# A change to a kernel

A Trainium2 kernel in raw Bass. Each change is traced through the code before it is run; then its result is given, and at the end why.

## The inputs

From the reference program:

~~~python
D_MODEL = 1024
BATCH = 1
SEQ = 256
DEPTH = 1
DEC_BATCH = 8
DEC_SEQ = 1
PAST_LEN = 2048
PAGE_SIZE = 128
A_HEADS = 8
QK_NOPE = 64
QK_ROPE = 32
V_DIM = 64
Q_LORA = 384
KV_LORA = 256
ROPE_BASE = 10000.0
Q_BLOCK = 128
ATTN_SCALE = (QK_NOPE + QK_ROPE) ** -0.5
S_HEADS = 16
S_HEAD_DIM = 64
D_INNER = S_HEADS * S_HEAD_DIM
S_GROUPS = 2
D_STATE = 128
CONV_W = 4
CONV_CH = D_INNER + 2 * S_GROUPS * D_STATE
CHUNK = 128
N_EXPERTS = 64
TOP_K = 6
N_EXP_GROUPS = 8
TOPK_GROUPS = 4
F_EXPERT = 256
F_SHARED = 256
ROUTE_SCALE = 2.5
EPS = 1e-6
IN_SPLITS = (Q_LORA, KV_LORA, QK_ROPE, D_INNER, CONV_CH, S_HEADS, D_MODEL, D_MODEL)
D_IN = Q_LORA + KV_LORA + QK_ROPE + D_INNER + CONV_CH + S_HEADS + 2 * D_MODEL
kernel_name = 'hybrid_mla_ssd_moe_step'
~~~

The reference program's inputs, by name, type and shape:

~~~text
x_prompt: float32 [1, 256, 1024]
x_sample: float32 [8, 1, 1024]
cache_ckv: float32 [1, 160, 128, 256]
cache_kpe: float32 [1, 160, 128, 32]
state_conv: float32 [1, 8, 3, 1536]
state_ssm: float32 [1, 8, 16, 64, 128]
page_table: int32 [8, 16]
c_prompt: float32 [1, 1024]
c_sample: float32 [8, 1024]
w_ada: float32 [1, 1024, 6144]
b_ada: float32 [1, 6144]
g_pre_mix: float32 [1, 1024]
g_post_mix: float32 [1, 1024]
g_pre_ffn: float32 [1, 1024]
g_post_ffn: float32 [1, 1024]
w_in: float32 [1, 1024, 5296]
g_q_a: float32 [1, 384]
w_q_b: float32 [1, 384, 768]
g_kv_a: float32 [1, 256]
w_uk: float32 [1, 256, 8, 64]
w_uv: float32 [1, 256, 8, 64]
w_o_attn: float32 [1, 512, 1024]
conv_w: float32 [1, 4, 1536]
conv_b: float32 [1, 1536]
dt_bias: float32 [1, 16]
a_log: float32 [1, 16]
d_skip: float32 [1, 16]
g_ssd: float32 [1, 1024]
w_o_ssd: float32 [1, 1024, 1024]
w_out: float32 [1, 1024, 1024]
w_router: float32 [1, 1024, 64]
b_router: float32 [1, 64]
w_gate_e: float32 [1, 64, 1024, 256]
w_up_e: float32 [1, 64, 1024, 256]
w_down_e: float32 [1, 64, 256, 1024]
w_gate_s: float32 [1, 1024, 256]
w_up_s: float32 [1, 1024, 256]
w_down_s: float32 [1, 256, 1024]
~~~

## The kernel

This version passes the check below. Parts that the changes do not touch are left out, as marked.

~~~python
from contextlib import ExitStack
import numpy as np
import concourse.bass as bass
from concourse import mybir
F32 = mybir.dt.float32
I32 = mybir.dt.int32
U32 = mybir.dt.uint32
ALU = mybir.AluOpType
ACT = mybir.ActivationFunctionType
AX = mybir.AxisListType
P = 128
D = 1024
KD = D // P
TP, TS = 256, 8
T = TP + TS
ROWS = 1 + TS
NH, NOPE, ROPE, VD = 8, 64, 32, 64
QH = NOPE + ROPE
QL, KVL = 384, 256
SCALE = QH ** -0.5
# ... lines 21 to 35 left out
SH, SP_, NS, SG = 16, 64, 128, 2
DI = SH * SP_
# ... lines 38 to 42 left out
NE, TOPK, NG, TOPG, FE = 64, 6, 8, 4, 256
EPG = NE // NG
ROUTE = 2.5
EPS = 1e-6
BIG = 1e30
NT = 3
TILE_ROWS = (128, 128, 8)
LB = 64
HB = LB // 2
# ... lines 52 to 58 left out
AT_ROWS = HI - 4 * 4 * D
AT_X = AT_ROWS - 4 * 2 * D
# ... lines 61 to 64 left out
EW = GU + 2 * D
# ... lines 66 to 88 left out
for _name, _n in (("ident", P), ("ones", P), ("causal_t", P), ("before", P), ("mask", P), ("cos", T), ("sin", T),
                  ("eps", 1), ("valid", NT), ("later", NBLK - NE),
                  ("count", MAXOVER), ("same_head", NH), ("code", NT), ("parity", 2), ("pair", NE // 2)):
# ... lines 92 to 99 stand in the diff
            return stack.enter_context(nc.semaphore(name))
        def sb(name, shape, dt=F32, stack=top):
            return stack.enter_context(nc.sbuf_tensor(name, shape, dt))
        bank = top.enter_context(nc.psum_tensor("bank", [P, 8, 512], F32))
# ... lines 104 to 115 left out
        row_of = place("row_of", [P, 4, D], AT_ROWS)
        x_rows = place("x_rows", [P, 2, D], AT_X)
# ... lines 118 to 129 left out
        def pcol(name, lo=0, n=None):
# ... lines 131 to 135 left out
        ident, ones, eps = ccol("ident"), ccol("ones"), ccol("eps")
# ... lines 137 to 145 left out
        def link(ins):
            order["dve"] += 1
            ins.then_inc(dve_order, 1)
            nc.vector.wait_ge(dve_order, order["dve"])
        def store(eng, dst, src):
            eng.dma_start(dst, src).then_inc(stored, 16)
# ... lines 152 to 165 left out
        def act_square(n, src, tiles, at=0):
            nc.scalar.activation(sq[:, at:at + tiles, :], src, ACT.Square).then_inc(squares_ready, 1)
        def pe_norm(n, tiles, b, at=0):
# ... lines 169 to 172 left out
        def act_root(n, dim, b):
# ... lines 174 to 176 left out
            nc.scalar.activation(root[:, :], bank[:, b, 0:T], ACT.Sqrt, bias=eps, scale=1.0 / dim).then_inc(root_ready, 1)
# ... lines 178 to 203 left out
        with ExitStack() as mix:
# ... lines 205 to 234 left out
            with ExitStack() as ph:
# ... lines 236 to 307 left out
                with nc.Block() as block:
# ... lines 309 to 439 left out
                    def _(act):
# ... lines 441 to 446 left out
                        act.activation(w2[:, :], w1[:, :], ACT.Exp, scale=-1.0).then_inc(exp_dt, 1)
# ... lines 448 to 454 left out
                        for t, (kind, i) in enumerate(tiles[n_dve:]):
                            act.wait_ge(win_done, n_dve + t + 1)
                            dst = {"z": gate_z, "ga": gate_a, "gb": gate_b}[kind]
# ... lines 458 to 463 left out
            with att_in:
# ... lines 465 to 501 left out
                with ExitStack() as ph:
# ... lines 503 to 515 left out
                    HH = NH // 2
# ... lines 517 to 523 left out
                    with nc.Block() as block:
# ... lines 525 to 538 left out
                        def _(act):
# ... lines 540 to 546 left out
                            def off_part(half):
                                act.wait_ge(s_done, half + 1)
                                act.copy(s[:, half * HH:(half + 1) * HH, P:2 * P], pair_scores(half)[:, :, 0:P]).then_inc(off_ready, 1)
                            def exps(half):
                                act.wait_ge(max_ready1, half + 1)
                                for hd in range(half * HH, (half + 1) * HH):
                                    act.activation(s[:, hd, 0:P], s[:, hd, 0:P], ACT.Exp, bias=mx[:, hd, 0:1], scale=SCALE,
                                                   accum_out=sm[:, hd, 0:1])
                                    ins = act.activation(s[:, hd, P:], s[:, hd, P:], ACT.Exp, bias=mx[:, hd, 1:2], scale=SCALE,
                                                         accum_out=sm[:, hd, 1:2])
# ... lines 557 to 565 left out
                        def _(pe):
# ... lines 567 to 589 left out
                            for half in range(2):
                                pe.wait_ge(k_took, (half + 1) * HH)
# ... lines 592 to 611 left out
                            def turn_probs(half):
                                pe.wait_ge(prob_ready, half + 1)
# ... lines 614 to 642 left out
                        def _(dve):
# ... lines 644 to 652 left out
                            def largest(half):
                                hs = slice(half * HH, (half + 1) * HH)
                                dve.wait_ge(s_done, half + 1)
                                link(dve.tensor_tensor(s[:, hs, 0:P], own_scores(half), mask, ALU.add))
                                dve.tensor_reduce(mx[:, hs, 0], s[:, hs, 0:P], AX.X, ALU.max)
                                dve.wait_ge(off_ready, half + 1)
                                link(dve.tensor_tensor(s[:, hs, 2 * P:], pair_scores(half)[:, :, P:], mask, ALU.add))
                                link(dve.tensor_reduce(mx[:, hs, 1], s[:, hs, P:], AX.X, ALU.max))
                                dve.tensor_scalar(mx[:, hs, :], mx[:, hs, :], -SCALE, None, ALU.mult).then_inc(max_ready1, 1)
                            def normalise(half):
                                hs = slice(half * HH, (half + 1) * HH)
                                dve.wait_ge(exp_done, half + 1)
# ... lines 665 to 689 left out
                with ExitStack() as ph:
# ... lines 691 to 726 left out
                    with nc.Block() as block:
# ... lines 728 to 735 left out
                        def _(pe):
# ... lines 737 to 807 left out
                            pe.transpose(bank[0:TS, 0, P:2 * P], total[:, :], ident).then_inc(stats_done, 1)
                            weigh(TS - 1)
                            pe.wait_ge(new_ready, 1)
                            pe.transpose(bank[:, 2, 0:TS], wfull[:, :, :].rearrange("p g h -> p (g h)"), ident[0:TS, 0:TS]).then_inc(wt_done, 1)
# ... lines 812 to 841 left out
                        def _(act):
                            for b in range(TS):
# ... lines 844 to 847 left out
                                act.activation(prob[b % 2][:, :], bank[:, 4 + b % 2, :], ACT.Exp, bias=neg_max[:, b:b + 1],
                                               scale=SCALE, accum_out=total[:, b:b + 1]).then_inc(exp5, 1)
# ... lines 850 to 855 left out
                        def _(dve):
# ... lines 857 to 899 left out
                            dve.tensor_tensor(wn[:, :, 0:NH], ex5[:, 4:5, :].to_broadcast([TS, TS, NH]),
                                              ident[0:TS, 0:TS].unsqueeze(2).to_broadcast([TS, TS, NH]), ALU.mult).then_inc(new_ready, 1)
# ... lines 902 to 929 left out
            with ExitStack() as ph:
                NC, HG = TP // CH, SH // SG
# ... lines 932 to 970 left out
                with nc.Block() as block:
# ... lines 972 to 987 left out
                    def _(pe):
                        def outers(pair):
                            pe.wait_ge(xs_took, 1)
                            pe.wait_ge(bm_ready, 1)
                            if pair:
                                pe.wait_ge(st_ready, 2 * pair)
# ... lines 994 to 1053 left out
                        pe.transpose(bank[0:4 * KD, 0, P:2 * P], vec[:, :, :].rearrange("p a k -> p (a k)"), ident).then_inc(tm_done, 1)
# ... lines 1055 to 1098 left out
                    def _(act):
# ... lines 1100 to 1118 left out
                        def prompt_squares(g):
                            act.wait_ge(gated, g + 1)
                            act.activation(squares[g], o_ssd[:, 4 * g:4 * g + 4, 0:TP], ACT.Square).then_inc(squares_ready, 1)
# ... lines 1122 to 1142 left out
                    def _(dve):
# ... lines 1144 to 1161 left out
                        def weigh_state(g):
                            hs = slice(g * HG, (g + 1) * HG)
# ... lines 1164 to 1167 left out
                        def weigh_out(g):
                            hs = slice(g * HG, (g + 1) * HG)
# ... lines 1170 to 1175 left out
                        def final_state(g):
                            hs = slice(g * HG, (g + 1) * HG)
# ... lines 1178 to 1181 left out
                            dve.tensor_tensor(hf[:, hs, :], hf[:, hs, :], got[1], ALU.add).then_inc(h_ready6, 1)
# ... lines 1183 to 1260 left out
            with ExitStack() as ph:
# ... lines 1262 to 1266 left out
                with nc.Block() as block:
# ... lines 1268 to 1271 left out
                    def _(sp):
# ... lines 1273 to 1275 left out
                        sp.dma_start(x_rows[:, :, :], io["x_rows"]).then_inc(rows_loaded, 16)
                        sp.wait_ge(vec_stored, 16)
                        sp.dma_start(row_of[:, :, :].rearrange("p a d -> p (a d)"), vec_rows.to_broadcast([P, 4 * D])).then_inc(rows_loaded, 16)
# ... lines 1279 to 1309 left out
                    def _(act):
                        act.activation(out_sq, out_sq, ACT.Square).then_inc(squares_s, 1)
                        act.wait_ge(sums_s, 1)
                        act.activation(roots[:, :, TP:T], bank[:, 6, 0:SG * TS].rearrange("p (g b) -> p g b", g=SG), ACT.Sqrt, bias=eps,
                                       scale=1.0 / (DI // SG)).then_inc(rooted_s, 1)
# ... lines 1315 to 1347 left out
        choice_rows = nc.dram_tensor("choice_rows", [T * TOPK, D], F32, kind="Internal").ap()
        with ExitStack() as moe:
# ... lines 1350 to 1357 left out
            tok_f = sb("tok_f", [P, NE // 2], stack=moe)
            hs = sb("hs", [P, 2, T], stack=moe)
# ... lines 1360 to 1364 left out
            slot_b = sb("slot_b", [P, EW], stack=moe)
            xg = [sb(f"xg{i}", [P, D], stack=moe) for i in range(2)]
# ... lines 1367 to 1396 left out
            with ExitStack() as ph:
# ... lines 1398 to 1408 left out
                notg = sb("notg", [P, NT, NG], stack=ph)
                one_c = sb("one_c", [P, NE], stack=ph)
                key = sb("key", [P, NT, NE], stack=ph)
                listed_f = sb("listed_f", [P, 2 * HB], stack=ph)
                listed_p = sb("listed_p", [P, 2 * HB, 2], stack=ph)
# ... lines 1414 to 1419 left out
                dummy = sb("spare", [P, 1], stack=ph)
# ... lines 1421 to 1427 stand in the diff
                ss_ready, rooted, x1_ready, h2_ready, tr_done, tr_took, srow_done, srow_took = (
# ... lines 1429 to 1434 left out
                with nc.Block() as block:
                    @block.sync
                    def _(sp):
                        sp.dma_start(w_r[:, :, :], io["w_units"][U_SDN, :, 2 * D:2 * D + KD * NE].rearrange("p (k e) -> p k e", k=KD)
                                     ).then_inc(w_r_in, 16)
# ... lines 1440 to 1451 left out
                    @block.gpsimd
# ... lines 1453 to 1458 stand in the diff
                        pool.dma_start(tok_rows[TP:T, :], rows_s[:, :]).then_inc(rows_stored, 16)
                        pool.wait_ge(h2_ready, 2)
# ... lines 1461 to 1466 stand in the diff
                    @block.tensor
                    def _(pe):
# ... lines 1469 to 1513 left out
                        pe.wait_ge(w_r_in, 16)
# ... lines 1515 to 1534 left out
                        pe.transpose(bank[0:NE, 5, 256 + P:256 + P + TS], key[0:TS, 1, :], ident[0:TS, 0:TS]).then_inc(key_done, 1)
# ... lines 1536 to 1539 left out
                        pe.matmul(bank[NE:2 * NE, 4, 0:P], key[:, 2, :], ident, start=True, stop=True).then_inc(key_done, 1)
# ... lines 1541 to 1550 left out
                    def _(act):
                        def square(i, src):
                            act.activation(junk, src, ACT.Square, accum_out=ss[:, i:i + 1]).then_inc(ss_ready, 1)
                            act.wait_ge(ss_ready, i + 1)
                            act.activation(rt[:, i:i + 1], ss[:, i:i + 1], ACT.Sqrt, bias=eps, scale=1.0 / D).then_inc(rooted, 1)
                        def sample_root(n):
                            act.wait_ge(s_summed, n + 1)
                            act.activation(root_s[:, :], sum_s[:, :], ACT.Sqrt, bias=eps, scale=1.0 / D).then_inc(s_rooted, 1)
# ... lines 1559 to 1562 left out
                        act.activation(sqs[:, :, :].rearrange("p k t -> p (k t)"), bank[:, 5, 0:KD * TS], ACT.Square).then_inc(sqs_ready, 1)
# ... lines 1564 to 1569 left out
                        act.activation(sqs[:, :, :], x1_s[:, :, :], ACT.Square).then_inc(sqs_ready, 1)
# ... lines 1571 to 1592 left out
                    def _(dve):
# ... lines 1594 to 1599 left out
                        def residual(j):
# ... lines 1601 to 1604 left out
                            dve.tensor_tensor(x_rows[:, j, :], h2[:, j, :], x_rows[:, j, :], ALU.add).then_inc(x1_ready, 1)
                            dve.wait_ge(x1_ready, j + 1)
                        def modulate(j):
# ... lines 1608 to 1611 left out
                            dve.tensor_tensor(h2[:, j, :], h2[:, j, :], row_of[:, 2, :], ALU.add).then_inc(h2_ready, 1)
# ... lines 1613 to 1616 left out
                        def sample_scale(n, src, gain_s, plus, dst, done):
# ... lines 1618 to 1621 left out
                            dve.tensor_tensor(dst, tmp_s[:, :, :], plus, ALU.add).then_inc(done, 1)
# ... lines 1623 to 1702 left out
            with ExitStack() as ph:
                NPAIR, NYO = NE // 2, 2
# ... lines 1705 to 1710 left out
                yo = [flat_sq[:, i * D:(i + 1) * D] for i in range(NYO)]
                wgt = sb("wgt", [P, NT, NE], stack=ph)
                e2 = sb("e2", [TS, NE], stack=ph)
                need = sb("need", [P, NT], stack=ph)
                cnt = sb("cnt", [1, NE], stack=ph)
                comb = sb("comb", [P, NCOMB], stack=ph)
# ... lines 1717 to 1723 stand in the diff
                wcol = sb("wcol", [P, NT, 1], stack=ph)
                w_sd = sb("w_sd", [P, 2, D], stack=ph)
                blocks = sb("blocks", [1, MAXOVER], I32, stack=ph)
                owners = sb("owners", [1, MAXOVER], I32, stack=ph)
# ... lines 1728 to 1734 stand in the diff
                assert nc.sbuf_base <= AT_SAMP
                pick = halves[0:1, 0:MAXOVER * (NBLK - NE)].rearrange("p (n b) -> p n b", n=MAXOVER)
                spare = slot_b[:, 0:2 * D].bitcast(I32)
                tab2_e, tab2_g = spare[0:LB, 0:NBLK - NE], spare[0:LB, NBLK - NE:2 * (NBLK - NE)]
                tab2_s = spare[0:LB, 2 * (NBLK - NE):3 * (NBLK - NE)]
# ... lines 1740 to 1753 stand in the diff
                ht_done, ht_ready, y_ready = sem("ht_done", ph), sem("ht_ready", ph), sem("y_ready", ph)
                comb_done, wgt_ready, wrow_done, w_ready = (sem("comb_done", ph), sem("wgt_ready", ph), sem("wrow_done", ph),
                                                            sem("w_ready", ph))
                cnt_done, over_ready, w6_ready, spread_done, wc_ready = (sem("cnt_done", ph), sem("over_ready", ph), sem("w6_ready", ph),
                                                                         sem("spread_done", ph), sem("wc_ready", ph))
# ... lines 1759 to 1765 left out
                taken2, dve_order2 = sem("taken2", ph), sem("dve_order2", ph)
# ... lines 1767 to 1772 stand in the diff
                def overflow(eng):
                    eng.wait_ge(over_ready, 1)
                    return eng.value_load(over[0:1, 0:1], min_val=0, max_val=MAXOVER)
                with nc.Block() as block:
                    @block.sync
                    def _(sp):
                        sp.dma_start(comb[:, :], io["comb"]).then_inc(comb_in, 16)
                        for e in range(NE):
# ... lines 1781 to 1786 left out
                            if e == SHARED_AT - 4:
                                sp.dma_start(w_sd[:, :, :], io["w_units"][U_SDN, :, 0:2 * D].rearrange("p (k c) -> p k c", k=2)
                                             ).then_inc(w_sd_in, 16)
                        more = overflow(sp)
                        with sp.If(more > 0):
                            sp.wait_ge(listed, 1)
                            with sp.Fori(0, more) as n:
                                e = sp.value_load(owners[0:1, bass.ds(n, 1)], min_val=0, max_val=NE - 1)
                                sp.dma_start(gu_at[0], io["w_e"][bass.ds(e, 1)].rearrange("a p c -> (a p) c")[:, 0:GU]).then_inc(w_in2, 16)
                                sp.dma_start(dn_at[0], io["w_e"][bass.ds(e, 1)].rearrange("a p c -> (a p) c")[:, GU:EW]).then_inc(w_in2, 16)
# ... lines 1797 to 1803 stand in the diff
                        sp.wait_ge(y_done, 3)
                        store(sp, io["y"][TP:T, :], y_s)
                        sp.wait_ge(stored, n_stored[0])
                    @block.gpsimd
                    def _(pool):
                        def scatter_samples(q):
                            pool.wait_ge(y_ready, 2 * q + 2)
                            pool.indirect_dma_start(choice_rows,
                                                    bass.IndirectOffsetOnAxis(ap=tab_s[:, q:q + 1].bitcast(U32), axis=0),
                                                    yo[q % NYO][0:LB, :], None, bounds_check=T * TOPK - 1,
                                                    oob_is_err=False).then_inc(y_out[q % NYO], 16)
                        for q in range(NPAIR):
                            if q + AHEAD < NPAIR:
                                gather(pool, q + AHEAD)
                            if q >= 2:
                                scatter_samples(q - 2)
# ... lines 1820 to 1828 stand in the diff
                                blk = pool.value_load(blocks[0:1, bass.ds(n, 1)], min_val=0, max_val=NBLK - NE - 1)
                                e = pool.value_load(owners[0:1, bass.ds(n, 1)], min_val=0, max_val=NE - 1)
                                pool.tensor_copy(gi[:, :], tab2_g[:, bass.ds(blk, 1)]).then_inc(idx2, 1)
                                pool.tensor_copy(si[:, :], tab2_s[0:HB, bass.ds(blk, 1)]).then_inc(idx2, 1)
                                pool.tensor_copy(ti[:, :], tok2[:, bass.ds(blk, 1)]).then_inc(idx2, 1)
                                pool.tensor_copy(wcol[:, :, :], wgt[:, :, bass.ds(e, 1)]).then_inc(idx2, 1)
                                pool.wait_ge(idx2, 4 * n + 4)
                                pool.sem_inc(pool_order, 1)
                                pool.indirect_dma_start(xg[0][0:LB, :], None, tok_rows,
# ... lines 1838 to 1850 left out
                    def _(pe):
                        def turn_half(q, h):
                            pe.wait_ge(x_in[q % AHEAD], 16 * (q // AHEAD + 1))
                            if 2 * q + h:
                                pe.wait_ge(xt_ready, 2 * q + h)
                            for i in range(KD // 2):
                                k = KD // 2 * h + i
                                mm = pe.transpose(bank[:, 5, i * P:(i + 1) * P], xg[q % AHEAD][:, k * P:(k + 1) * P], ident)
                            mm.then_inc(xt_done, 1)
                        def down_half(q, h, b):
# ... lines 1861 to 1867 stand in the diff
                                    for l in range(2):
                                        lo = l * LB + e % 2 * HB
                                        mm = pe.matmul(bank[lo:lo + HB, b, :], ht[e % 4][:, k, l * HB:(l + 1) * HB],
                                                       dn_w[e % SLOTS][:, k, h * 512:(h + 1) * 512], start=(k == 0), stop=(k == 1))
                            mm.then_inc(half_done, 1)
                        def combine(n):
# ... lines 1874 to 1876 left out
                            for l in range(2):
                                at = slice(l * LB, (l + 1) * LB)
                                mm = pe.matmul(bank[:, 2 * l + h, :], wmat[q % 2][at, :], yo[q % NYO][at, h * 512:(h + 1) * 512],
                                               start=(q == 0), stop=(q == NPAIR - 1))
                            mm.then_inc(comb_done, 1)
# ... lines 1882 to 1890 left out
                        def counts():
                            for i, tiles in enumerate(((0, 1), (2,))):
# ... lines 1893 to 1896 left out
                        def spread_weights():
                            pe.wait_ge(comb_in, 16)
                            pe.wait_ge(w6_ready, 1)
                            pe.matmul(bank[0:TS * TOPK, 7, 2 * P:2 * P + TOPK], spread, w6[:, :], start=True, stop=True).then_inc(spread_done, 1)
                        def sample_rows(n):
                            for i in range(2):
# ... lines 1903 to 1908 stand in the diff
                            for k in range(2):
                                pe.matmul(bank[:, 2 * j + h, :], hs[:, k, j * P:(j + 1) * P], w_sd[:, k, h * 512:(h + 1) * 512],
# ... lines 1911 to 1913 left out
                        for e in range(NE):
                            pe.wait_ge(gu_in[e % SLOTS], 16 * (e // SLOTS + 1))
                            pe.wait_ge(xt_ready, e // 2 * 2 + 2)
# ... lines 1917 to 1937 left out
                            if e == 10:
                                pe.wait_ge(wc_ready, 1)
# ... lines 1940 to 1943 left out
                            if e == 9:
# ... lines 1945 to 1950 stand in the diff
                            for k in range(2):
# ... lines 1952 to 1956 left out
                        down_half(NPAIR - 1, 0, 6)
                        down_half(NPAIR - 1, 1, 5)
                        combine(NE - 2)
                        combine(NE - 1)
                        with pe.If(more > 0):
# ... lines 1962 to 1971 left out
                            with pe.Fori(0, more) as n:
# ... lines 1973 to 1993 left out
                                for h in range(2):
                                    for k in range(2):
                                        for l in range(2):
                                            mm = pe.matmul(bank[l * LB:l * LB + HB, 6 - h, :], ht[0][:, k, l * HB:(l + 1) * HB],
# ... lines 1998 to 2002 left out
                                for h in range(2):
                                    for l in range(2):
                                        at = slice(l * LB, (l + 1) * LB)
                                        mm = pe.matmul(bank[:, 4 + 2 * l + h, :], wmat[0][at, :], yo[0][at, h * 512:(h + 1) * 512],
                                                       start=True, stop=True)
                                mm.then_inc(comb_done2, 1)
# ... lines 2009 to 2020 stand in the diff
                        def rows_half(n):
# ... lines 2022 to 2025 left out
                            act.copy(xt[q % 2][:, KD // 2 * h:KD // 2 * (h + 1), :], bank[:, 5, :].rearrange("p (k n) -> p k n", n=P)
                                     ).then_inc(xt_ready, 1)
# ... lines 2028 to 2038 left out
                        with act.If(more > 0):
                            act.wait_ge(comb_done, NE)
                            with act.Fori(0, more) as n:
# ... lines 2042 to 2044 left out
                                act.activation(sg[0][:, :], bank[0:LB, 4, 0:FE], ACT.Silu).then_inc(sg_ready2, 1)
# ... lines 2046 to 2061 stand in the diff
                            q, h = n // 2, n % 2
                            dve.wait_ge(half_done, n + 1)
                            if q >= NYO:
                                dve.wait_ge(comb_done, 2 * (q - NYO) + h + 1)
                                dve.wait_ge(y_out[q % NYO], 16 * (q // NYO))
                            dve.tensor_copy(yo[q % NYO][:, h * 512:(h + 1) * 512], bank[:, b, :]).then_inc(y_ready, 1)
                        def weights():
                            valid = ccol("valid")
                            link(dve.tensor_tensor(wgt[:, :, :], chosen[:, :, :], score[:, :, :], ALU.mult))
                            link(dve.tensor_reduce(need[:, :], wgt[:, :, :], AX.X, ALU.add))
# ... lines 2072 to 2085 left out
                        def weight_matrix(q):
# ... lines 2087 to 2089 left out
                            if q >= 2:
                                dve.wait_ge(comb_done, 2 * (q - 2) + 2)
                            dve.scalar_tensor_tensor(wmat[q % 2][:, :], iota, tok_f[:, q:q + 1], bank[:, 7, P:2 * P],
                                                     ALU.is_equal, ALU.mult).then_inc(w_ready, 1)
                        def count_blocks():
# ... lines 2095 to 2098 left out
                            for r in range(1, ROUNDS):
                                ins = dve.tensor_scalar(behind[:, (r - 1) * NE:r * NE], cnt[:, :], float(r * HB), None, ALU.is_gt)
                            link(ins)
                            link(dve.tensor_tensor_scan(behind_n[:, :], one_r[:, :], behind[:, :], 0.0, ALU.mult, ALU.add))
                            dve.tensor_copy(over[:, :], behind_n[:, NBLK - NE - 1:]).then_inc(over_ready, 1)
                        def spread_out():
# ... lines 2105 to 2111 stand in the diff
                                dve.wait_ge(ht_done, e - 1)
                            dve.tensor_tensor(hh[e % 2][:, :], sg[e % 2][:, :], bank[LB:2 * LB, 4, 0:FE], ALU.mult).then_inc(hh_ready, 1)
# ... lines 2114 to 2124 left out
                            if 1 <= e <= TOPK:
                                weight_of(e - 1)
                            elif e == TOPK + 1:
                                count_blocks()
                            elif e == 9:
                                spread_out()
                            elif 12 <= e < 20:
# ... lines 2132 to 2137 stand in the diff
                        half_out(NE - 1, 5)
                        with dve.If(more > 0):
# ... lines 2140 to 2176 left out
                            with dve.Fori(0, more) as n:
# ... lines 2178 to 2181 left out
                                dve.scalar_tensor_tensor(wmat[0][:, :], iota, ti[:, 0:1], bank[:, 7, P:2 * P],
                                                         ALU.is_equal, ALU.mult).then_inc(w_ready2, 1)
                                dve.wait_ge(y_done2, n + 1)
                                for l in range(2):
                                    for h in range(2):
                                        at = slice(l * LB, l * LB + HB)
                                        ins = dve.tensor_copy(yo[0][at, h * 512:(h + 1) * 512], bank[at, 6 - h, :])
                                ins.then_inc(y_ready2, 1)
                                dve.wait_ge(comb_done2, n + 1)
                                dve.tensor_copy(y_more, bank[:, 4:8, :]).then_inc(taken2, 1)
# ... lines 2192 to 2206 stand in the diff
    return w.reshape(k, P, n, c).transpose(2, 1, 0, 3)
# ... lines 2208 to 2210 left out
def lay_out(i):
# ... lines 2212 to 2216 left out
    a["x_rows"] = xs[0:TP].reshape(2, P, D).transpose(1, 0, 2)
# ... lines 2218 to 2220 left out
    at = np.cumsum([0, QL, KVL, ROPE, DI, CC, SH, D, D])
    part = [w[:, at[n]:at[n + 1]] for n in range(8)]
    half = ROPE // 2
# ... lines 2224 to 2255 left out
        lo, hi = PARAMS[name]
# ... lines 2257 to 2263 left out
    lo = PARAMS["heads"][0]
# ... lines 2265 to 2269 left out
def constants():
    con = np.zeros((P, NCON), np.float32)
    def put(name, v):
        lo, hi = CONSTS[name]
# ... lines 2274 to 2280 left out
    half = ROPE // 2
    place = np.concatenate([np.arange(TP), np.full(TS, PAST)]).astype(np.float32)
    inv = (np.float32(10000.0) ** (-np.arange(half, dtype=np.float32) / half)).astype(np.float32)
# ... lines 2284 to 2287 left out
    put("later", np.arange(NBLK - NE)[None, :])
    put("count", np.arange(1, MAXOVER + 1)[None, :])
    put("same_head", r[:, None] % 32 == np.arange(NH)[None, :])
    tok = np.array([0, TP, P])[None, :] + r[:, None]
    put("valid", (np.arange(NT)[None, :] != 1) | (r[:, None] < TS))
    put("code", NOWHERE + 1 - 8 * tok)
    put("parity", r[:, None] % 2 == np.arange(2)[None, :])
    put("pair", r[:, None] % NE // 2 == np.arange(NE // 2)[None, :])
    comb = np.zeros((P, NCOMB), np.float32)
    comb[:, 0:P] = r[None, :] + P * (r[:, None] >= LB)
    pair = np.arange(TS * TOPK)
# ... lines 2299 to 2305 stand in the diff
    from concourse.bass_utils import run_bass_kernel_spmd
# ... lines 2307 to 2325 left out
~~~

## The check

Each version is built for the chip and then run in the instruction-level simulator with its race detector on. The run must end, and the outputs must be finite and agree with the reference within bounds. A version can fail by a data race, a semaphore race, a deadlock, NaN or inf, wrong values, a read of memory that it has not written, or a refusal by the build. The simulator fills memory that was never written with NaN and refuses most reads of bytes that still belong to an earlier tile.

## Change 1, to the kernel above

~~~diff
--- before.py
+++ after.py
@@ -92,8 +92,11 @@
     CONSTS[_name] = (_at, _at + _n)
     _at += _n
 NCON = _at
-NCOMB = P + TS * TOPK + TOPK + TS
+NCOMB = P + TS * TOPK + TOPK + TS + TS
 SHARED_AT = 24
+SHARED_S_AT = 40
+LAST_AT = 50
+SUMMED = LB + TS
 def build(nc, io):
     with ExitStack() as top:
         def sem(name, stack=top):
@@ -1421,7 +1424,7 @@
                 junk, part_s = flat_sq[:, 0:D], flat_sq[:, D:2 * D]
                 h2t = x
                 assert nc.sbuf_base <= AT_SAMP
-                w_r_in, cleared = sem("w_r_in", ph), sem("cleared", ph)
+                w_r_in, cleared, rows_cleared = sem("w_r_in", ph), sem("cleared", ph), sem("rows_cleared", ph)
                 sp_done, part_took, t_done, ssum_done, sqs_ready, ones_done, s_summed, s_rooted, x1s_ready, h2s_ready = (
                     sem("sp_done", ph), sem("part_took9", ph), sem("t_done", ph), sem("ssum_done", ph), sem("sqs_ready", ph),
                     sem("ones_done", ph), sem("s_summed", ph), sem("s_rooted", ph), sem("x1s_ready", ph), sem("h2s_ready", ph))
@@ -1453,6 +1456,8 @@
                     def _(pool):
                         for i in range(2):
                             pool.memset(xg[i][:, :], 0.0).then_inc(cleared, 1)
+                        pool.wait_ge(cleared, 1)
+                        pool.dma_start(choice_rows[TP * TOPK:T * TOPK, :], xg[0][0:TS * TOPK, :]).then_inc(rows_cleared, 16)
                         pool.wait_ge(h2_ready, 1)
                         pool.dma_start(tok_rows[0:P, :], h2[:, 0, :]).then_inc(rows_stored, 16)
                         pool.wait_ge(srow_took, 1)
@@ -1461,6 +1466,7 @@
                         pool.dma_start(tok_rows[P:TP, :], h2[:, 1, :]).then_inc(rows_stored, 16)
                         pool.wait_ge(cleared, 2)
                         pool.wait_ge(rows_stored, 48)
+                        pool.wait_ge(rows_cleared, 16)
                         pool.wait_ge(tab_ready, 1)
                         for e in range(2):
                             gather(pool, e)
@@ -1717,7 +1723,8 @@
                 w6 = sb("w6", [TS, TOPK], stack=ph)
                 picked_s = sb("picked_s", [TS * TOPK, TOPK], stack=ph)
                 wv_s = sb("wv_s", [TS * TOPK, 1], stack=ph)
-                wc_s = sb("wc_s", [TS * TOPK, TS], stack=ph)
+                wc_s = sb("wc_s", [SUMMED, TS], stack=ph)
+                w_last = sb("w_last", [LB, TS], stack=ph)
                 gi = sb("gi", [LB, 1], I32, stack=ph)
                 si = sb("si", [HB, 1], I32, stack=ph)
                 ti = sb("ti", [P, 1], stack=ph)
@@ -1728,7 +1735,8 @@
                 found = sb("found", [1, MAXOVER], stack=ph)
                 found_e = sb("found_e", [1, MAXOVER], stack=ph)
                 spare2 = sb("spare2", [P, 1], stack=ph)
-                sums = sb("sums", [P, NT], stack=ph)
+                sums = sb("sums", [P, 5], stack=ph)
+                rest_of = sb("rest_of", [P, 2], stack=ph)
                 inv = sb("inv", [P, NT], stack=ph)
                 on_s = slice(LB, LB + TS)
                 rows_t = flat_x[on_s, 0:2 * D].rearrange("p (j d) -> p j d", j=2)
@@ -1740,14 +1748,15 @@
                 tok2_i, tok2_j = spare[:, 3 * (NBLK - NE):4 * (NBLK - NE)], spare[:, 4 * (NBLK - NE):5 * (NBLK - NE)]
                 tok2 = slot_b[:, 5 * (NBLK - NE):6 * (NBLK - NE)]
                 more_f = slot_b[:, 6 * (NBLK - NE):6 * (NBLK - NE) + (ROUNDS - 1) * HB].rearrange("p (r b) -> p r b", b=HB)
-                cr_s = slot_b[0:TS * TOPK, 2 * D:3 * D]
+                cr_s = w_sd[0:SUMMED, 0, :]
                 y_s = slot_b[on_s, 2 * D:3 * D]
                 y = slot_b[:, 3 * D:5 * D].rearrange("p (j d) -> p j d", j=2)
                 y_more = slot_b[:, 3 * D:5 * D].rearrange("p (b c) -> p b c", b=4)
                 junk = slot_b[:, 5 * D:6 * D]
                 iota, spread = comb[:, 0:P], comb[0:TS, P:P + TS * TOPK]
                 rank_of, place_of = (comb[0:TS * TOPK, P + TS * TOPK:P + TS * TOPK + TOPK],
-                                     comb[0:TS * TOPK, P + TS * TOPK + TOPK:])
+                                     comb[0:TS * TOPK, P + TS * TOPK + TOPK:P + TS * TOPK + TOPK + TS])
+                samples = comb[0:LB, P + TS * TOPK + TOPK + TS:]
                 comb_in, w_sd_in = sem("comb_in", ph), sem("w_sd_in", ph)
                 y_out = [sem(f"y_out{i}", ph) for i in range(NYO)]
                 xt_ready, sg_ready, hh_ready = sem("xt_ready", ph), sem("sg_ready", ph), sem("hh_ready", ph)
@@ -1767,6 +1776,8 @@
                 listed, list_order, more_ready, more_done = (sem("listed", ph), sem("list_order", ph), sem("more_ready", ph),
                                                              sem("more_done", ph))
                 scattered, rows_in = sem("scattered", ph), sem("rows_in", ph)
+                shs_done, shs_took, last_done, last_ready = sem("shs_done", ph), sem("shs_took", ph), sem("last_done", ph), sem("last_ready", ph)
+                half_scaled, rest_ready = sem("half_scaled", ph), sem("rest_ready", ph)
                 sum_done, inv_in, inv_rooted, y_done = (sem("sum_done", ph), sem("inv_in", ph),
                                                         sem("inv_rooted", ph), sem("y_done", ph))
                 rowt_done, rowt_took, act_order = sem("rowt_done", ph), sem("rowt_took", ph), sem("act_order", ph)
@@ -1797,7 +1808,8 @@
                                 sp.wait_ge(y_done2, n + 1)
                                 sp.sem_inc(sp_order, 1)
                         sp.wait_ge(scattered, 1)
-                        sp.dma_start(cr_s, choice_rows[TP * TOPK:T * TOPK, :]).then_inc(rows_in, 16)
+                        sp.wait_ge(shs_took, 4)
+                        sp.dma_start(cr_s[0:TS * TOPK, :], choice_rows[TP * TOPK:T * TOPK, :]).then_inc(rows_in, 16)
                         for j in range(2):
                             sp.wait_ge(y_done, j + 1)
                             store(sp, io["y"][j * P:(j + 1) * P, :], y[:, j, :])
@@ -1820,9 +1832,8 @@
                             if q == NPAIR // 2:
                                 more = overflow(pool)
                         scatter_samples(NPAIR - 2)
-                        scatter_samples(NPAIR - 1)
-                        for half in range(NYO):
-                            pool.wait_ge(y_out[half], 16 * NPAIR // NYO)
+                        pool.wait_ge(y_out[0], 16 * (NPAIR // 2))
+                        pool.wait_ge(y_out[1], 16 * (NPAIR // 2 - 1))
                         with pool.If(more > 0):
                             pool.wait_ge(listed, 1)
                             with pool.Fori(0, more) as n:
@@ -1861,7 +1872,9 @@
                             pe.wait_ge(ht_ready, 2 * q + 2)
                             for e in (2 * q, 2 * q + 1):
                                 pe.wait_ge(dn_in[e % SLOTS], 16 * (e // SLOTS + 1))
-                            if 2 * q + h:
+                            if b == 5:
+                                pe.wait_ge(xt_ready, NE)
+                            elif 2 * q + h:
                                 pe.wait_ge(y_ready, 2 * q + h)
                             for k in range(2):
                                 for e in (2 * q, 2 * q + 1):
@@ -1903,6 +1916,19 @@
                                 k = 2 * (n % 4) + i
                                 mm = pe.transpose(bank[0:TS, 7, (2 + i) * P:(3 + i) * P], (samp[:, 2, k, :], x1_s[:, k, :])[n // 4], ident)
                             mm.then_inc(rowt_done, 1)
+                        def shared_rows(n):
+                            if n == 0:
+                                pe.wait_ge(w_sd_in, 16)
+                            for k in range(2):
+                                mm = pe.matmul(bank[on_s, 7, 256:512], hs[:, k, TP:T], w_sd[:, k, n * 256:(n + 1) * 256],
+                                               start=(k == 0), stop=(k == 1))
+                            mm.then_inc(shs_done, 1)
+                        def last_weights():
+                            for e in (NE - 2, NE - 1):
+                                lo = e % 2 * HB
+                                mm = pe.matmul(bank[lo:lo + HB, 7, 256:256 + TS], wgt[0:TS, 1, e:e + 1].to_broadcast([TS, HB]), ident[0:TS, 0:TS],
+                                               start=True, stop=True)
+                            mm.then_inc(last_done, 1)
                         def shared_down(n):
                             j, h = n // 2, n % 2
                             pe.wait_ge(w_sd_in, 16)
@@ -1945,6 +1971,14 @@
                                 spread_weights()
                             if 12 <= e < 20:
                                 sample_rows(e - 12)
+                            if SHARED_S_AT < e <= SHARED_S_AT + 4:
+                                pe.wait_ge(shs_took, e - SHARED_S_AT)
+                            if SHARED_S_AT <= e < SHARED_S_AT + 4:
+                                shared_rows(e - SHARED_S_AT)
+                            if e == LAST_AT:
+                                last_weights()
+                            elif e == LAST_AT + 1:
+                                pe.wait_ge(last_ready, 1)
                             if e % 2:
                                 weight_rows(e // 2)
                             pe.wait_ge(hh_ready, e + 1)
@@ -2009,12 +2043,14 @@
                                 pe.wait_ge(added2, n + 1)
                                 pe.sem_inc(pe_order, 1)
                         pe.wait_ge(ht_ready, NE)
-                        for i, b in enumerate((4, 7)):
-                            for k in range(2):
-                                pe.matmul(bank[on_s, b, :], hs[:, k, TP:T], w_sd[:, k, i * 512:(i + 1) * 512], start=(k == 0), stop=False)
+                        pe.wait_ge(wc_ready, 1)
+                        pe.wait_ge(last_ready, 1)
                         pe.wait_ge(rows_in, 16)
                         for i, b in enumerate((4, 7)):
-                            mm = pe.matmul(bank[on_s, b, :], wc_s[:, :], cr_s[:, i * 512:(i + 1) * 512], start=False, stop=True)
+                            pe.matmul(bank[on_s, b, :], wc_s[:, :], cr_s[:, i * 512:(i + 1) * 512], start=True, stop=False)
+                        for i, b in enumerate((4, 7)):
+                            mm = pe.matmul(bank[on_s, b, :], w_last[:, :], yo[(NPAIR - 1) % NYO][0:LB, i * 512:(i + 1) * 512],
+                                           start=False, stop=True)
                         mm.then_inc(sum_done, 1)
                     @block.scalar
                     def _(act):
@@ -2046,16 +2082,21 @@
                                 act.wait_ge(added2, n + 1)
                                 act.sem_inc(act_order, 1)
                         act.activation(spare2[:, :], eps, ACT.Sqrt)
-                        act.wait_ge(comb_done, NE)
-                        def tail_root(n, at, acc):
-                            act.activation(junk[at, :].rearrange("p (a b) -> p a b", a=2), acc, ACT.Square,
-                                           accum_out=sums[at, n:n + 1]).then_inc(inv_in, 1)
-                            act.wait_ge(inv_in, n + 1)
-                            act.activation(inv[at, n:n + 1], sums[at, n:n + 1], ACT.Sqrt, bias=eps[at, :], scale=1.0 / D).then_inc(inv_rooted, 1)
-                        for j in range(2):
-                            tail_root(j, slice(0, P), bank[:, 2 * j:2 * j + 2, :])
+                        def square(n, at, acc, out):
+                            act.activation(out, acc, ACT.Square, accum_out=sums[at, n:n + 1]).then_inc(inv_in, 1)
+                        for h in range(2):
+                            act.wait_ge(comb_done, NE - 1 + h)
+                            for j in range(2):
+                                square(2 * h + j, slice(0, P), bank[:, 2 * j + h, :], slot_b[:, (2 * h + j) * 512:(2 * h + j + 1) * 512])
+                                if h:
+                                    act.wait_ge(rest_ready, 1)
+                                    act.wait_ge(inv_in, 3 + j)
+                                    act.activation(inv[:, j:j + 1], sums[:, 2 + j:3 + j], ACT.Sqrt, bias=rest_of[:, j:j + 1], scale=1.0 / D
+                                                   ).then_inc(inv_rooted, 1)
                         act.wait_ge(sum_done, 1)
-                        tail_root(2, on_s, bank[on_s, 4:8:3, :])
+                        square(4, on_s, bank[on_s, 4:8:3, :], junk[on_s, :].rearrange("p (a b) -> p a b", a=2))
+                        act.wait_ge(inv_in, 5)
+                        act.activation(inv[on_s, 2:3], sums[on_s, 4:5], ACT.Sqrt, bias=eps[on_s, :], scale=1.0 / D).then_inc(inv_rooted, 1)
                     @block.vector
                     def _(dve):
                         def half_out(n, b):
@@ -2105,7 +2146,9 @@
                             dve.wait_ge(spread_done, 1)
                             link(dve.tensor_tensor(picked_s[:, :], bank[0:TS * TOPK, 7, 2 * P:2 * P + TOPK], rank_of, ALU.mult))
                             link(dve.tensor_reduce(wv_s[:, :], picked_s[:, :], AX.X, ALU.add))
-                            dve.tensor_scalar(wc_s[:, :], place_of, wv_s[:, 0:1], None, ALU.mult).then_inc(wc_ready, 1)
+                            link(dve.memset(wc_s[:, :], 0.0))
+                            dve.tensor_copy(wc_s[on_s, :], ident[on_s, LB:LB + TS])
+                            dve.tensor_scalar(wc_s[0:TS * TOPK, :], place_of, wv_s[:, 0:1], None, ALU.mult).then_inc(wc_ready, 1)
                         for e in range(NE):
                             dve.wait_ge(sg_ready, e + 1)
                             if e >= 2:
@@ -2132,6 +2175,14 @@
                                 n = e - 12
                                 dve.wait_ge(rowt_done, n + 1)
                                 dve.tensor_copy(rows_t[:, n // 4, n % 4 * 256:(n % 4 + 1) * 256], bank[0:TS, 7, 256:512]).then_inc(rowt_took, 1)
+                            elif SHARED_S_AT <= e < SHARED_S_AT + 4:
+                                n = e - SHARED_S_AT
+                                dve.wait_ge(shs_done, n + 1)
+                                dve.tensor_copy(w_sd[on_s, 0, n * 256:(n + 1) * 256], bank[on_s, 7, 256:512]).then_inc(shs_took, 1)
+                            elif e == LAST_AT:
+                                dve.wait_ge(last_done, 1)
+                                dve.scalar_tensor_tensor(w_last[:, :], samples, tok_f[0:LB, NPAIR - 1:NPAIR], bank[0:LB, 7, 256:256 + TS],
+                                                         ALU.is_equal, ALU.mult).then_inc(last_ready, 1)
                             if e == NE // 2:
                                 more = overflow(dve)
                         half_out(NE - 2, 6)
@@ -2192,15 +2243,26 @@
                                 dve.wait_ge(taken2, n + 1)
                                 dve.sem_inc(dve_order2, 1)
                                 dve.tensor_tensor(bank[:, 0:4, :], bank[:, 0:4, :], y_more, ALU.add).then_inc(added2, 1)
-                        def tail_row(n, at, acc, gain_row, plus, dst):
+                        gains = row_of[:, 3, :]
+                        for h in range(2):
+                            cols = slice(h * 512, (h + 1) * 512)
+                            dve.wait_ge(comb_done, NE - 1 + h)
+                            if h == 0:
+                                dve.wait_ge(inv_in, 2)
+                                dve.tensor_scalar(rest_of[:, :], sums[:, 0:2], 1.0 / D, EPS, ALU.mult, ALU.add).then_inc(rest_ready, 1)
+                            for j in range(2):
+                                dve.tensor_tensor(y[:, j, cols], bank[:, 2 * j + h, :], gains[:, cols], ALU.mult).then_inc(half_scaled, 1)
+                        def tail_row(n, at, plus, dst):
                             dve.wait_ge(inv_rooted, n + 1)
                             link(dve.reciprocal(inv[at, n:n + 1], inv[at, n:n + 1]))
-                            link(dve.scalar_tensor_tensor(dst.rearrange("p (a b) -> p a b", a=2), acc, inv[at, n:n + 1],
-                                                          gain_row.rearrange("p (a b) -> p a b", a=2), ALU.mult, ALU.mult))
-                            dve.tensor_tensor(dst, dst, plus, ALU.add).then_inc(y_done, 1)
+                            dve.scalar_tensor_tensor(dst, dst, inv[at, n:n + 1], plus, ALU.mult, ALU.add).then_inc(y_done, 1)
+                        dve.wait_ge(half_scaled, 4)
                         for j in range(2):
-                            tail_row(j, slice(0, P), bank[:, 2 * j:2 * j + 2, :], row_of[:, 3, :], x_rows[:, j, :], y[:, j, :])
-                        tail_row(2, on_s, bank[on_s, 4:8:3, :], rows_t[:, 0, :], rows_t[:, 1, :], y_s)
+                            tail_row(j, slice(0, P), x_rows[:, j, :], y[:, j, :])
+                        dve.wait_ge(sum_done, 1)
+                        link(dve.tensor_tensor(y_s.rearrange("p (a b) -> p a b", a=2), bank[on_s, 4:8:3, :],
+                                               rows_t[:, 0, :].rearrange("p (a b) -> p a b", a=2), ALU.mult))
+                        tail_row(2, on_s, rows_t[:, 1, :], y_s)
 OUTPUTS = {"y": [T, D], "ckv": [P, 2, T], "kpe": [ROPE, T], "conv_p": [P, KC, CW - 1], "conv_s": [P, KC, CW - 1, TS],
            "ssm_p": [P, SH, SP_], "ssm_s": [P, TS, SH, SP_]}
 def tiles_of(w, n, k=KD, c=P):
@@ -2299,7 +2361,8 @@
     at = P + TS * TOPK
     comb[0:TS, P:at] = np.arange(TS)[:, None] == pair[None, :] // TOPK
     comb[0:TS * TOPK, at:at + TOPK] = pair[:, None] % TOPK == np.arange(TOPK)[None, :]
-    comb[0:TS * TOPK, at + TOPK:] = pair[:, None] // TOPK == np.arange(TS)[None, :]
+    comb[0:TS * TOPK, at + TOPK:at + TOPK + TS] = pair[:, None] // TOPK == np.arange(TS)[None, :]
+    comb[:, at + TOPK + TS:] = TP + np.arange(TS)[None, :]
     return {"consts": con, "comb": comb, "rope_row": np.broadcast_to((r[:, None] % ROPE).astype(np.float32), (P, TS * NPG // 4))}
 def kernel(**inputs):
     import concourse.bacc as bacc
~~~

### Trace

1. Hunks in order.
- Constants: NCOMB grows by 8; SHARED_S_AT=40, LAST_AT=50, SUMMED=72.
- Router phase: `rows_cleared`; Pool writes zeros to `choice_rows[1536:1584]` from `xg[0][0:48]`.
- Tiles: `wc_s` [72,8], `w_last` [64,8], `sums` [P,5], `rest_of` [P,2]; `cr_s` moves to `w_sd[0:72,0,:]`; `samples` is a view of `comb`.
- Six semaphores; SP waits `shs_took` 4.
- Pool drops the scatter of pair 31 and waits 256 and 240 on `y_out`.
- `down_half` into bank 5 waits `xt_ready` 64.
- PE: `shared_rows` at e=40..43, `last_weights` at e=50, both in bank 7; new tail matmuls in banks 4 and 7.
- ACT: squares per bank, two-part root. DVE: `wc_s` fill, copies into `w_sd`, `w_last`, early gain multiply.
- Host: `comb` gains token codes 256..263.

2. Clearing. Is `xg[0]` zero when read, and still zero until the DMA ends? `pool.wait_ge(cleared, 1)` follows memset 0, the first increment from that engine. Before the first gather into `xg[0]` stands `pool.wait_ge(rows_cleared, 16)`, the full DMA count. Later scatters sit behind it on Pool, so no zero row can land over a scattered one.

3. Pool counts. Scatters now run for q=0..30: 16 even pairs give `y_out[0]`=256 and 15 odd pairs give `y_out[1]`=240. The waits are 16*16 and 16*15. `half_out` for q=31 asks `16 * (31 // 2)` = 240. No wait exceeds its supply.

4. Does a sample's result from experts 62 and 63 still arrive? Its `choice_rows` row stays zero, so `wc_s` adds nothing there. `last_weights` puts `wgt[0:8,1,e]` on partitions 0..31 (e=62) and 32..63 (e=63), columns 256..263: lhsT [8,32] with an 8x8 identity gives out[m,t]=wgt[t]. `down_half` places expert rows at `l * LB + e % 2 * HB`, so rows 0..63 match l=0, the half that `scatter_samples` also used. `w_last` keeps rows whose `tok_f` equals 256+t. The printed `code` uses base TP for tile 1, which fits; the lines filling `tok_f` are left out. Overflow writes `yo[0]`, while the tail reads `yo[31 % 2]`, that is `yo[1]`.

5. The 72-row product. `wc_s` is zeroed under `link`, rows 64..71 get an identity, rows 0..47 the weights. `cr_s` rows 0..47 come from DRAM; 48..63 retain finite `w_sd` weights times zero; 64..71 hold the shared-expert rows. No NaN source: every row of `w_sd` was loaded, and `w_sd_in` is waited for in `shared_rows(0)`.

6. Does overwriting `w_sd` damage a later read? Trip 0: PE reads columns 0..255 of both k, DVE waits `shs_done` 1 and writes partitions 64..71, k=0, columns 0..255. Trip 1 reads 256..511, and trip 3 reads 768..1023. No trip rereads an overwritten column. The calls of `shared_down` are in left-out lines near e=24, and PE completes matmuls in order. SP writes rows 0..47 only after `shs_took` 4.

7. Bank 7 in the loop. At e=41 PE waits `shs_took` 1 before the second write; at e=44 it waits 4; at e=51 `last_ready` 1 precedes the next `weight_rows`. e=40 and e=50 are even, so no `weight_rows` runs in those iterations. The point where DVE calls `weight_matrix` is left out; `sample_rows` starts at even e=12 with the same neighbours. DVE reaches its `shs_done` wait after hh(40), and PE issues `shared_rows(0)` before waiting `hh_ready` 41, so no cycle forms.

8. Bank 5. `down_half(31,1,5)` previously waited `y_ready` 63. Its bank's reader is the ACT copy, which increments `xt_ready` twice per pair: 64 at the end. Bank 6 still uses `y_ready` 62. The substitution guards the right reader.

9. PE tail. `hh_ready` 64 covers DVE reads of bank 4, `ht_ready` 64 the hidden-state turn, `last_ready` 1 and `wc_ready` 1 the operands. Bank 4 starts, bank 7 starts, then each accumulates with start=False; each group's own bit state in quadrant 2 survives because the banks differ. K=72 then K=64, output partitions 64..71, 512 columns: legal.

10. ACT tail. Squares for h=0 need `comb_done` 63, after which banks 0 and 2 are final while PE writes 1 and 3. Scratch is `slot_b[:,0:2048]`; `y` is 3072..5119, `y_s` 2048..3071. PE order puts `down_half(31,1)` before `combine(62)`, so 63 also ends all reads of weights in `slot_b`. With overflow, ACT's last `added2` wait follows Pool's table copies. `sums` 0,1 become `rest_of` = s/D+EPS, waited by `rest_ready`; the root adds sums 2+j, `inv_in` 3 and 4. `inv_rooted` reaches 1, 2, 3. The arithmetic equals the old mean square.

11. DVE tail. `wait_ge(half_scaled, 4)` closes the in-place read of `y`; the fifth square waits `inv_in` 5. SBUF inputs of `tail_row(2)` all start at partition 64.

12. PSUM reads by two engines. For h=0, DVE waits `inv_in` 2, so ACT has left banks 0 and 2. For h=1 both wait `comb_done` 64: may ACT square bank 1 while DVE multiplies from it? Likewise after `sum_done` both read banks 4 and 7. No semaphore separates these reads; formerly DVE waited `inv_rooted`. The Trainium skill's PSUM page counts ScalarE-read with VectorE-read on one bank and quadrant as a collision. No byte is changed by either, so an ordinary race (one write at least) is absent; whether the check flags two reads cannot be told from the printed lines.

13. Space grows by under 200 bytes per partition; the `AT_SAMP` assertion cannot be totalled.

14. Weighing. Values, counts and write orders close. The riskiest new access is the unordered pair of reads in step 12, a hazard on silicon; as a data race it has no writer. The riskiest write, into `w_sd`, is closed by `sp.wait_ge(shs_took, 4)` and `shs_done`. A pass is forecast, with a bank conflict as the main alternative.

Verdict before the run: it passes the check (chance of passing: 69 in 100).

### Result

The version failed with a data race.

~~~text
PsumBankConflict: PSUM bank conflict (core 0): DVE READ(bank) and the earlier Activation READ(bank) both use PSUM bank 1, partitions 0-31, and nothing orders them: the earlier instruction is Activation instruction #417 and engine DVE is only synchronized with Activation instructions through #416.
Prior Instruction I-9611 : ACT Activation wait:S[comb_done]>=64 out=[dt.float32@slot_b_set+1024:[[6144, 128], [1, 512]], dt.float32@sums_set+2:[[5, 128], [1, 1]]] in=[dt.float32@bank_set+512:[[4096, 128], [1, 512]], 0, 1, 0] func=ActivationFunctionType.Square  update:S[inv_in]++1
Current Instruction I-10590 : DVE TensorTensor wait:S[comb_done]>=64 out=[dt.float32@slot_b_set+3584:[[6144, 128], [1, 512]]] in=[dt.float32@bank_set+512:[[4096, 128], [1, 512]], dt.float32@row_of_49_set+3584:[[4096, 128], [1, 512]]] op=AluOpType.mult  update:S[half_scaled]++1
~~~

## Trying a fix

Step 12 found this fault: I-9611 is the ACT square of bank 1 and I-10590 the DVE gain multiply, both behind `comb_done` 64 only. DVE must wait for `inv_in` 3 and 4 at h=1, and for 5 in the sample tail, where banks 4 and 7 carry the same slip.

~~~diff
--- before.py
+++ after.py
@@ -2252,4 +2252,5 @@
                                 dve.tensor_scalar(rest_of[:, :], sums[:, 0:2], 1.0 / D, EPS, ALU.mult, ALU.add).then_inc(rest_ready, 1)
                             for j in range(2):
+                                dve.wait_ge(inv_in, 2 * h + j + 1)
                                 dve.tensor_tensor(y[:, j, cols], bank[:, 2 * j + h, :], gains[:, cols], ALU.mult).then_inc(half_scaled, 1)
                         def tail_row(n, at, plus, dst):
@@ -2261,4 +2262,5 @@
                             tail_row(j, slice(0, P), x_rows[:, j, :], y[:, j, :])
                         dve.wait_ge(sum_done, 1)
+                        dve.wait_ge(inv_in, 5)
                         link(dve.tensor_tensor(y_s.rearrange("p (a b) -> p a b", a=2), bank[on_s, 4:8:3, :],
                                                rows_t[:, 0, :].rearrange("p (a b) -> p a b", a=2), ALU.mult))
~~~

Square 2*h+j reads bank 2*j+h and raises `inv_in` to 2*h+j+1, so each multiply now follows ACT's read of its bank; `inv_in` 5 does so for banks 4 and 7. No cycle forms: `rest_ready` is raised before the new waits, and square 4 needs only PE. The counts end at 5, and no space is added. The remaining risk is a fault in the unexecuted sample tail or wrong values there, which the first stop may have hidden. Chance of passing: 86 in 100.

The patched version passed the check.

The run confirms that these waits clear the conflict; neither hunk was tested alone, and the patched version was not run on a chip. The patch cures the fault, giving up overlap of ACT's and DVE's reads within each bank; at h=0 the added waits repeat `inv_in` 2. "DVE must wait" is too strong: ACT could wait instead. "square 4 needs only PE" is false: ACT first passes `act.wait_ge(rest_ready, 1)`, which DVE raises.

## Why change 1 failed

The rule is in the result, which counts a PSUM bank conflict as a data race, and in the message: two engines may not use one PSUM bank and partition range unless something orders them, even when both only read.

Before the change, `dve.wait_ge(inv_rooted, n + 1)` preceded every DVE read of an accumulator in `tail_row`. The change moved those reads into gain multiplies ahead of that wait.

The fault can also show on a chip (not run): the Trainium skill's PSUM page reports that overlapping ScalarE and VectorE reads of one bank and quadrant raise `PSUM_COLLISION` and mostly return wrong data.

The trace in hindsight. Step 12 asked about the exact pair and cited the collision rule. Its remark that "an ordinary race (one write at least) is absent" is true, and it left the checker's view open. The check's printed list does not name a PSUM bank conflict, and only the result files it under data races; but the PSUM page includes reads against reads, so the hazard itself could be settled from the text. The error lies in step 14, which let "as a data race it has no writer" outweigh that hazard and forecast a pass.

The second place in step 12, banks 4 and 7 after `sum_done`, is a fault of the same kind in the failing version; the patched version orders it with `inv_in` 5.

Step 11 is false on one point: the fifth square waits for `sum_done`; it is the root after it that waits for `inv_in` 5.

To carry over. When a tail is split so that ScalarE and VectorE both read the same PSUM accumulators, check each bank for a semaphore between the two reads; a shared wait on the matmul orders neither against the other.
